# A change to a kernel

A Trainium2 kernel in raw Bass. Each change is traced through the code before it is run; then its result is given, and at the end why.

## The inputs

From the reference program:

~~~python
D_MODEL = 1024
BATCH = 1
SEQ = 512
DEPTH = 1
CHUNK = 64
MIX_WIDTH = D_MODEL
ATTN_WIDTH = MIX_WIDTH // 2
N_HEADS = 8
HEAD_DIM = ATTN_WIDTH // N_HEADS
POOL_WIDTH = MIX_WIDTH - ATTN_WIDTH
POOL_WINDOWS = (2, 4, 8, 16)
N_POOL_GROUPS = len(POOL_WINDOWS)
POOL_GROUP = POOL_WIDTH // N_POOL_GROUPS
IN_WIDTH = 3 * ATTN_WIDTH + N_HEADS + POOL_WIDTH
D_FF = -(-(8 * D_MODEL) // (3 * 256)) * 256
Q_BLOCK = 128
EPS = 1e-6
DEPTH_2 = 2
ROPE_THETA = 500000.0
NORM_EPS = 1e-6
N_MIXERS = 2
DA_HEADS = 8
DA_HEAD_DIM = D_MODEL // (2 * DA_HEADS)
DA_ROT = DA_HEAD_DIM // 4
MLA_HEADS = 16
MLA_Q_RANK = 384
MLA_KV_RANK = 256
MLA_NOPE = 64
MLA_ROPE = 32
MLA_V = 64
FFN_HIDDEN = 2816
CONV_WIDTH = 3
N_DA_LAYERS = (DEPTH_2 + N_MIXERS - 1) // N_MIXERS
N_MLA_LAYERS = DEPTH_2 // N_MIXERS
_drawn_inputs = setup_inputs
def setup_inputs(seed=0):
    out = dict(first_inputs(seed))
    for name, value in second_inputs(seed + 1).items():
        if name != "x":
            out[name + "_2"] = value
    return out
def setup_inputs(seed=0):
    import zlib
    import numpy as np
    out = dict(_drawn_inputs(seed))
    spreads = {}
    factors = {'attn_norm_g_2': 4.182,
     'ffn_norm_g_2': 6.633,
     'da_lam_q1_2': 8.0,
     'da_subln_g_2': 7.915,
     'mla_q_norm_g_2': 21.463,
     'mla_kv_norm_g_2': 23.728,
     'ffn_conv_b_2': 6.418,
     'final_norm_g_2': 32.286}
    for name, (base, spread) in spreads.items():
        noise = np.random.default_rng([zlib.crc32(name.encode()), seed]).standard_normal(out[name].shape)
        drawn = base * np.exp(spread * noise) if base else spread * noise
        out[name] = __import__('jax').numpy.asarray(drawn.astype(out[name].dtype))
    for name, factor in factors.items():
        out[name] = (out[name] * factor).astype(out[name].dtype)
    return out
~~~

## The kernel

This version passes the check below. Parts that the changes do not touch are left out, as marked.

~~~python
from contextlib import ExitStack
import concourse.bass as bass
from concourse import mybir
P = 128
S = 512
D = 1024
SLOT = 1024
FW = 528
EPS = 1e-6
PARTS = (range(0, 4), range(4, 8), range(8, 11))
BIG = float(2.0 ** 100)
F32 = mybir.dt.float32
# ... lines 13 to 16 left out
C_ID, C_MA, C_MC, C_ONE = 0, 128, 256, 384
# ... lines 18 to 23 left out
V_N1, V_N2, V_FG, V_AN, V_FN, V_PS, V_QN, V_KN, V_SL, V_CV = 0, 8, 16, 24, 40, 56, 60, 63, 65, 66
V_END = 66 + 352
LN_EXP = "natural_log_exp_and_others"
NT, NFS, NB, NRAW, NSP = 34, 9, 8, 2, 3
STN = 8
WAIT = "wait"
SIGNALS = {
# ... lines 31 to 37 stand in the diff
    "diag": {"dve": 1}, "over": {"pe": 1}, "over_copy": {"act": 1},
    "tok_qk": {"act": 1}, "tok_q": {"act": 1}, "tok_k": {"act": 1}, "tok_lat": {"act": 1}, "tok_f": {"act": 1},
    "rope": {"pool": 3}, "heads": {"pe": 1},
    "key_row": {"act": 1}, "score": {"pe": 1}, "max": {"dve": 1}, "exp": {"act": 1},
    "p_one": {"dve": 2}, "p_two": {"dve": 4}, "turn": {"pe": 1}, "value": {"pe": 1},
    "o_sq": {"act": 1}, "o_copy": {"act": 1}, "o_scale": {"dve": 1},
    "gate_in": {"dve": 2}, "gate_exp": {"act": 2}, "gate_log": {"dve": 1}, "gate_sum": {"pe": 1},
    "gate_base": {"dve": 1}, "gate_rows": {}, "gate_cq": {"act": 1},
    "scaled": {"dve": 1}, "silu": {"act": 1}, "tap2": {"act": 1}, "tap1": {"dve": 1}, "tap0": {"dve": 1},
    "prod": {"dve": 1}, "u_zero": {"pool": 1}, "window": {"pool": 1}, "ramp": {"pool": 1}, "less": {"dve": 1},
    "fg_cols": {"dve": 1}, "settle": {"dve": 1}, "lam_in": {"dve": 1}, "lam_exp": {"act": 1}, "lam": {"dve": 3},
# ... lines 49 to 53 left out
        self.kind = kind
# ... lines 55 to 57 left out
    done = turned = False
# ... lines 59 to 62 left out
        self.i, self.free, self.ready = i, [], []
class Ring:
    def __init__(self, n):
        self.fr = [Slot(i) for i in range(n)]
    def get(self):
        s = self.fr.pop(0)
        s.ready = []
        return s
    def put(self, s, *done):
        s.free = list(done)
        self.fr.append(s)
class Engine:
    def __init__(self, e):
        self.e, self.past = e, {}
    def wait_ge(self, sem, count):
        if self.past.get(id(sem), 0) < count:
            self.past[id(sem)] = count
            self.e.wait_ge(sem, count)
def counts(items):
    out = []
    for x in items:
        if isinstance(x, list):
            out += counts(x)
        elif x is not None:
            out.append(x)
    return out
LAG = {"pe": 100.0, "act": 40.0, "dve": 40.0, "pool": 120.0}
HIDDEN = {"pe": 0.0, "act": 85.0, "dve": 80.0, "pool": 0.0}
PATIENCE = {"pe": 100.0, "act": 60.0, "dve": 60.0, "pool": 0.0}
def width_of(ap):
    n = 1
    for x in ap.shape[1:]:
        n *= x
    return n
def takes(kind, eng, f):
    def mm(n):
        return max(110.0, n / 2.19)
    def act(n, cols=0):
        return 170.0 + 93.0 * cols + 0.83 * n
    def dve(n):
        return 150.0 + 1.04 * n
# ... lines 104 to 109 stand in the diff
            return 3 * mm(512)
        if kind == "score":
            return (3 if f["gate"] is None else 4) * mm((f["i"] + 1) * P) + 62
        if kind == "value":
            return 3 * sum(mm(n * P) for n in range(1, 5))
        if kind == "turn":
            return 110.0 * (f["i"] + 1)
        if kind == "sums":
            return 450.0 * len(f["xs"])
        return {"gate_sum": 2500.0, "vec": 150.0}.get(kind, 440.0)
    if eng == "act":
        if kind in ("hi", "square"):
            return act(width_of(f["src"]), 0 if isinstance(f["scale"], float) else 1)
        if kind == "exp":
# ... lines 124 to 130 stand in the diff
        if kind == "lo":
            n = width_of(f["src"])
            return dve(n) if f["scale"] is None else 1.45 * dve(n) if f["src"].shape[0] == P and n == S else 1.1 * dve(n)
        if kind == "max":
            return dve(width_of(f["src"]))
        if kind == "p_one":
# ... lines 137 to 143 stand in the diff
        return 5000.0 if width_of(f["v1"]) == 256 else 2100.0
    return {"acc": 1595.0, "window": 1250.0, "kpe_copy": 1130.0, "k_zero": 520.0, "ramp": 220.0}.get(kind, 120.0)
def build(nc, a, out):
    with ExitStack() as ctx:
        def sb(name, shape, dt):
            return ctx.enter_context(nc.sbuf_tensor(name, shape, dt))
        def sem(name):
            return ctx.enter_context(nc.semaphore(name))
        XT = sb("XT", [P, 8, S], F32)
        RAW = sb("RAW", [P, NRAW, SLOT], F32)
        WH = sb("WH", [P, NSP, SLOT], F32R)
        WL = sb("WL", [P, NSP, SLOT], F32R)
        CN = sb("CN", [P, C_END], F32)
        RC = sb("RC", [P, 384], F32R)
        VEC = sb("VEC", [P, V_END], F32)
        TOK = sb("TOK", [P, 4, 672], F32)
        FS = sb("FS", [P, NFS, FW], F32)
        R = sb("R", [P, NT, S], F32R)
        KT = sb("KT", [P, 16, S], F32R)
        PT = sb("PT", [P, 2, 20 * P], F32R)
        SM = sb("SM", [P, 640], F32)
        BK = [ctx.enter_context(nc.psum_tensor(f"bk{i}", [P, S], F32)) for i in range(NB)]
        on = {f"{kind}_{eng}": sem(f"{kind}_{eng}") for kind, engs in SIGNALS.items() for eng in engs}
        s_raw = [sem(f"s_raw{i}") for i in range(NRAW)]
        s_x = [sem(f"s_x{i}") for i in range(4)]
        s_id, s_n1, s_cv, s_cn, s_st, s_tri, s_lm, s_c, s_fin = (sem(n) for n in (
            "s_id", "s_n1", "s_cv", "s_cn", "s_st", "s_tri", "s_lm", "s_c", "s_fin"))
        s_out = [sem(f"s_out{i}") for i in range(8)]
        IDN, ONES = CN[:, C_ID:C_ID + P], CN[:, C_ONE:C_ONE + P]
        IDR, MASK_C, MASK_H = RC[:, 0:P], RC[:, P:2 * P], RC[:, 2 * P:3 * P]
        def col(c):
            return VEC[:, c:c + 1]
        steps, made, newest = [], {}, {}
# ... lines 177 to 184 left out
        strands, ready_at, free_at = [], {}, dict.fromkeys(LAG, 0.0)
# ... lines 186 to 204 left out
        def step(kind, **fields):
            return kind, fields
# ... lines 207 to 214 left out
        serial, hot = [0], []
        def spawn(gen, rank=1):
            serial[0] += 1
            strands.append(Strand(gen, (rank, serial[0])))
            return strands[-1]
# ... lines 220 to 248 left out
        tiles, fsl, banks = Ring(NT), Ring(NFS), Ring(NB)
        taken = {"gemm": 0, "one": 0}
        cap = {"gemm": NB, "one": 4, "kept": 0}
        def bank(use="one"):
            while not banks.fr or taken[use] >= cap[use]:
                yield None
            taken[use] += 1
            b = banks.get()
            b.use = use
            return b
        def put_bank(b, *done):
            taken[b.use] -= 1
            banks.put(b, *done)
# ... lines 262 to 271 left out
        def fill(pair, n=0):
            while len(tiles.fr) < 2 + n:
                yield None
            pair.h, pair.l = tiles.get(), tiles.get()
            return pair
        queue = []
        def ticket():
            t = Group()
            queue.append(t)
            return t
        def fill_by(t, pairs):
            while queue[0] is not t:
                yield None
            for p in pairs:
                yield from fill(p, cap["kept"])
            queue.pop(0)
        def drop(pair, *done):
            tiles.put(pair.h, *done)
            tiles.put(pair.l, *done)
        def halves(dst_h, dst_l, src, after, scale=None, free=()):
            hi = yield step("hi", dst=dst_h, src=src, scale=1.0 if scale is None else scale, after=counts([*after, *free]))
            lo = yield step("lo", dst=dst_l, src=src, high=dst_h, scale=scale, after=[hi.act])
            return lo.dve
        def split_pair(pair, src, after, scale=None, rows=slice(0, P)):
            h, l = pair.h, pair.l
            lo = yield from halves(R[rows, h.i, :], R[rows, l.i, :], src, after, scale, h.free + l.free)
            pair.ready = [lo]
            return lo
        chunks = []
        def chunk(nk, width, *pieces):
            chunks.append((nk, width, pieces))
        def wap(w, r0, nk, c0, cw):
            return w[r0:r0 + nk * P, c0:c0 + cw].rearrange("(t p) c -> p t c", p=P)
        w_in, w_out = a["w_in"][0], a["w_out"][0]
        w_gate, w_up, w_down = a["w_gate"][0], a["w_up"][0], a["w_down"][0]
# ... lines 307 to 315 stand in the diff
                    chunk(n, 264, (0, wap(w, k * P, n, vo + g * 256, 256)), (256, wap(w, k * P, n, extra, 8)))
            else:
                for k in (0, 4):
                    chunk(4, 256, (0, wap(w, k * P, 4, vo + g * 256, 256)))
        def plan_rows(w, r0, nk):
            for c in (0, 512):
                for k in range(0, nk, 2):
                    chunk(2, 512, (0, wap(w, r0 + k * P, 2, c, 512)))
        def plan_last_rows(w, r0):
            for k in (0, 1):
                chunk(1, 1024, (0, wap(w, r0 + k * P, 1, 0, 1024)))
        def plan_ffn(part, pieces, down):
            for fb in PARTS[part]:
                for k in range(0, 8, 2):
# ... lines 330 to 336 stand in the diff
        plan_rows(w_out, 0, 2)
        chunk(4, 128, (0, a["w_pool"][0].rearrange("g c d -> c g d")))
        plan_rows(w_out, 512, 4)
        plan_last_rows(w_out, 256)
        for part in range(len(PARTS)):
            plan_ffn(part, ((w_gate, 0), (w_up, 0)), w_down)
        for g in range(4):
            plan_qk(qkv, g, 0, 1024)
# ... lines 345 to 352 left out
        for k in range(0, 8, 2):
            chunk(2, 512, (0, wap(m_in, k * P, 2, 0, 512)))
        for k in (0, 4):
            chunk(4, 160, (0, wap(m_in, k * P, 4, 512, 160)))
        for g in range(4):
# ... lines 358 to 361 left out
            chunk(2, 512, (0, wap(ukv, 0, 2, g * 512, 512)))
# ... lines 363 to 367 left out
        landed, lands, w_split, w_low, w_used = [], {}, {}, {}, {}
        raw_cnt = [0] * NRAW
        for n, (nk, width, pieces) in enumerate(chunks):
            raw_cnt[n % NRAW] += 16 * len(pieces)
            landed.append(raw_cnt[n % NRAW])
        at, wires = [0], [0.0]
        def coming(n, t):
            nk, width, _ = chunks[n]
            wires[0] = max(wires[0], t) + nk * width * P * 4 / 190.0
            ready_at[id(s_raw[n % NRAW]), landed[n]] = wires[0] + 2500.0
        def high_weights(which):
            for n in which:
# ... lines 380 to 392 stand in the diff
                    coming(n + NRAW, at_time(lo.dve))
        def weights():
            n = at[0]
            at[0] += 1
            while n not in w_low:
                yield None
            return n, chunks[n][0], w_low[n].dve
        def newest_use():
            return w_used[at[0] - 1]
        def gemm_f(X, nk_total, nm, evict, m0=0):
            bk, k = [None] * nm, 0
            while k < nk_total:
                n, nk, split = yield from weights()
                xs = [X[k + j] for j in range(nk)]
                while any(x.ready is None for x in xs):
                    yield None
                for m in range(nm):
                    if bk[m] is None:
                        bk[m] = yield from bank("gemm")
# ... lines 412 to 418 left out
        def gemm_t(X, nk_total, width, evict):
            bk, k = [None] * 4, 0
            while k < nk_total:
                n, nk, split = yield from weights()
# ... lines 423 to 425 left out
                for t in range(4):
                    if bk[t] is None:
                        bk[t] = yield from bank("gemm")
                    st = yield step("gemm_t", n=n, t=t, bank=bk[t].i, width=width, xs=[(x.h.i, x.l.i) for x in xs], start=k == 0,
                                    stop=k + nk == nk_total, after=counts([split, *[x.ready for x in xs], *(bk[t].free if k == 0 else [])]))
                    if t == 3:
                        w_used[n] = st.pe
                    if k + nk == nk_total:
                        spawn(evict(t, bk[t], st.pe))
                k += nk
        def root(x, n, inv_d, after):
            v, l, y, c, o = (small(n) for _ in range(5))
            st = yield step("root_in", x=x, v=v, inv_d=inv_d, after=counts(after))
# ... lines 439 to 441 left out
        class Norm:
            rooted = spread = b = None
            shut, uses, squared = False, 0, None
            def __init__(self, g=0, split=True, cols=None, sq_cols=None, bc=True, inv_d=1.0 / D, scaled=False):
                self.inv_d, self.bcast, self.scaled = inv_d, bc, scaled
                self.cols, self.sq_cols, self.g, self.split = cols, sq_cols, g, split
                self.sums = [None, None]
# ... lines 449 to 456 stand in the diff
                    spawn(self.square(f, 1), 2)
            def make(self, f):
                yield from fill(self.X[f])
                sc = self.cols[:, f:f + 1] if self.cols is not None else col(self.g + f)
                yield from split_pair(self.X[f], XT[:, f, :], x_done[f], sc)
            def square(self, f, which):
                sc = 1.0 if which == 0 else self.sq_cols[:, f:f + 1]
                s = yield from fslot()
                sq = yield step("square", dst=FS[:, s.i, 0:S], src=XT[:, f, :], scale=sc, after=counts([x_done[f], s.free]))
                self.squared = sq.act
                if self.sums[which] is None:
                    self.sums[which] = (s, sq.act)
                else:
# ... lines 470 to 473 left out
                    st = yield step("acc", acc=FS[:, acc.i, 0:S], x=FS[:, s.i, 0:S], after=counts([before, sq.act]))
                    self.sums[which] = (acc, st.pool)
                    fsl.put(s, st.pool)
                self.whole[which] += 1
            def total(self):
                r = self
                n = 2 if r.sq_cols is not None else 1
# ... lines 481 to 528 left out
        x_done = [[] for _ in range(8)]
# ... lines 530 to 542 left out
        def last_residual(O, nxt):
            ws, add = [], add_x(nxt)
            for ms in (range(6), range(6, 8)):
                bk = {}
                for k in (0, 1):
                    if len(ws) == k:
                        ws.append((yield from weights()))
                    n, _, split = ws[k]
                    while O[k].ready is None:
                        yield None
                    for m in ms:
                        if k == 0:
                            bk[m] = yield from bank("gemm")
                        st = yield step("gemm_f", n=n, m=m, bank=bk[m].i, xs=[(O[k].h.i, O[k].l.i)], start=k == 0, stop=k == 1,
                                        after=counts([split, O[k].ready, *(bk[m].free if k == 0 else [])]))
                        if k == 1:
                            spawn(add(m, bk[m], st.pe))
                    if m == 7:
                        w_used[n] = st.pe
            for pair in O:
                drop(pair, newest_use())
        def landing(s, t):
            ready_at[id(s), 16] = t
            return (s, 16)
# ... lines 567 to 606 stand in the diff
            put_bank(b, st.act)
            flags.vec = True
        def constants():
            while any(x.ready is None for x in N.X):
                yield None
            yield from vectors(V_N2, 66)
            fsl.put(stg[0], newest["act"])
            yield step("consts", after=[(s_cn, 16)])
            flags.consts = True
            b = yield from bank()
            st = yield step("cvec", bank=b.i, src=FS[0:88, stg[1].i, 0:4 * P], after=counts(b.free))
# ... lines 618 to 630 stand in the diff
        def turn_heads(c0, width, n, after, ups, put):
            b = yield from bank()
            st = yield step("heads", bank=b.i, c0=c0 + n * width, width=width, after=counts([b.free, after]))
            ups.append(st.pe)
            done = yield from put(n, BK[b.i], st.pe)
            put_bank(b, *done)
        def q_tiles(rows, Q):
            def put(n, bank, done):
                lo = yield from split_pair(Q[n], bank[0:rows, :], [done], rows=slice(0, rows))
                return [lo]
            return put
        def k_tiles(base):
            def put(n, bank, done):
                parts, his = [(base + (2 * n + x) * 2, slice(64 * x, 64 * x + 64)) for x in (0, 1)], []
                for i, r in parts:
                    st = yield step("hi", dst=KT[r, i, :], src=bank[r, :], scale=1.0, after=counts([done, kfree[i], kfree[i + 1]]))
                    his.append(st.act)
                for (i, r), hi in zip(parts, his):
                    st = yield step("lo", dst=KT[r, i + 1, :], src=bank[r, :], high=KT[r, i, :], scale=None, after=[hi])
                    kready[i] = [st.dve]
                return [st.dve]
            return put
        def k_tiles64(base):
            def put(n, bank, done):
                i = base + 2 * n
                while i not in lat.k:
                    yield None
                lo = yield from halves(KT[0:64, i, :], KT[0:64, i + 1, :], bank[0:64, :], [done], None, kfree[i] + kfree[i + 1])
                kready[i] = [lo, lat.k[i]]
                return [lo]
            return put
        def attention(groups, kind, lag):
# ... lines 663 to 667 left out
            state.scored = state.turned = state.headed = 0
            state.halves = {}
            def key_rows(G, h, u):
                while u > state.scored + 2 or not (flags.consts and G.gated) or not tiles.fr:
# ... lines 672 to 741 left out
            def values(n):
# ... lines 743 to 747 left out
                pair = G.O[h if kind == "da" else h // 2]
# ... lines 749 to 762 left out
                O = BK[b.i]
# ... lines 764 to 782 left out
                else:
                    rows = slice(64 * odd, 64 * odd + 64)
# ... lines 785 to 825 left out
        def qkv_group(G, g, N, kind, spent, prior=None, before=None, between=None):
# ... lines 827 to 889 left out
        def gates():
# ... lines 891 to 908 left out
            cut = yield from split_pair(c, BK[b.i][0:8, :], [st.pe], rows=slice(0, 8))
# ... lines 910 to 966 left out
        def mix():
            n, nk, split = yield from weights()
# ... lines 969 to 1040 left out
        def settle(N):
# ... lines 1042 to 1047 left out
        def lam_sums():
            s = yield from fslot()
            emit("lam_load", i=s.i, after=counts(s.free))
            ready_at[id(s_lm), 64] = free_at["dve"] + 4000.0
            ls, subg = small(4), small(1)
            st = yield step("lam_in", i=s.i, ls=ls, after=[(s_lm, 64)])
            fsl.put(s, st.dve)
            st = yield step("lam_exp", ls=ls, after=[st.dve])
            st = yield step("lam", ls=ls, subg=subg, after=[st.act])
            for G in Gs:
                G.nlam, G.subg = ls[:, 3:4], subg
# ... lines 1059 to 1119 left out
        def mla_group(G, g, prior, before):
# ... lines 1121 to 1165 left out
            for n in range(4):
                spawn(turn_k(n))
                spawn(turn_q(n))
# ... lines 1169 to 1173 left out
            if g == 3:
                for pair in CX:
                    drop(pair, newest_use())
        fgg = small(8)
        def products():
            cap["gemm"], cap["kept"] = 5, 3
            spawn(gates(), 0)
            yield from qkv_group(A0, 0, N, "fg", False)
            attention([A0, A1], "fg", 2)
            yield from qkv_group(A1, 1, N, "fg", False, A0)
# ... lines 1184 to 1189 stand in the diff
            yield from residual(MX, 4)
            N2 = Norm(g=V_N2)
            spawn(gates_over())
            cap["gemm"] = 6
            yield from last_residual(A1.O, N2)
            st = yield step("fg_cols", dst=fgg, after=[])
            cap["gemm"], cap["kept"] = NB, 0
            last = Group()
            def da_norm():
                last.n = Norm(cols=fgg, sq_cols=VEC[:, V_FG:V_FG + 8])
                return last.n
# ... lines 1201 to 1207 stand in the diff
                prior, before = (Gs[g - 1] if g else A1), (Gs[g - 2] if g > 1 else None)
                yield from qkv_group(Gs[g], g, ND, "da", g == 3, prior, before, first_part() if g == 2 else None)
            for g in (1, 2):
                yield from till(Gs[g])
                yield from residual(Gs[g].O, 2)
            N3 = Norm(g=V_FN)
            cap["gemm"] = 6
            yield from last_residual(Gs[3].O, N3)
            cap["gemm"] = NB
# ... lines 1217 to 1221 left out
            cap["gemm"] = 5
            for f in range(5):
                spawn(turn_lat(f), 0)
            spawn(latents(), 0)
# ... lines 1226 to 1255 left out
        def one_out(NL, t, c, g):
# ... lines 1257 to 1259 left out
            st = yield step("out_scale", dst=FS[:, o.i, 0:S], bank=b.i, r=NL.r[:, t:t + 1], g=FS[:, g.i, 0:S],
                            after=counts([st.pe, o.free, NL.rooted]))
            put_bank(b, st.dve)
            emit("out_store", t=t, c=c, src=FS[:, o.i, 0:S], after=[st.dve])
            fsl.put(o, (s_out[2 * t + c], 16))
        spawn(products(), 3)
        run()
        assert at[0] == len(chunks)
        def sync_program(e):
            w = Engine(e)
            def load(n):
                nk, width, pieces = chunks[n]
                dst = RAW[:, n % NRAW, 0:nk * width].rearrange("p (t c) -> p t c", c=width)
                for o, src in pieces:
                    e.dma_start(dst[:, :, o:o + src.shape[2]], src).then_inc(s_raw[n % NRAW], 16)
            x = a["x"][0]
            xq = x.rearrange("(t p) c -> p t c", p=P)
# ... lines 1277 to 1284 stand in the diff
            for name in ("norm1_g", "norm2_g", "final_g", "attn_norm_g_2", "ffn_norm_g_2", "pool_scale", "mla_q_norm_g_2",
                         "mla_kv_norm_g_2", "da_subln_g_2"):
                v = a[name].rearrange("(t p) -> t p", p=P) if name == "final_g" else a[name].rearrange("l (t p) -> (l t) p", p=P)
                if r0:
                    e.dma_start(FS[r0:r0 + v.shape[0], stg[0].i, 0:P], v).then_inc(s_st, 16)
                r0 += v.shape[0]
# ... lines 1291 to 1297 left out
            for st in steps:
                if st.kind == "load":
                    w.wait_ge(*st.of.dve)
                    load(st.n)
# ... lines 1302 to 1307 left out
                elif st.kind == "gate_rows":
                    for done in st.after:
                        w.wait_ge(*done)
                    for r0, src, dst in st.rows:
                        e.dma_start(FS[r0:29 + r0:4, dst, 0:S], R[0:8, src, :].bitcast(F32)).then_inc(s_c, 16)
# ... lines 1313 to 1317 left out
                elif st.kind == "fin_load":
                    for done in st.after:
                        w.wait_ge(*done)
                    for c in (0, 1):
                        src = a["final_norm_g_2"][512 * c:512 * c + 512].partition_broadcast(P)
                        e.dma_start(FS[:, st.at[c], 0:S], src).then_inc(s_fin, 16)
# ... lines 1324 to 1330 left out
        def tensor_program(e):
# ... lines 1332 to 1339 left out
            for st in steps:
                k = st.kind
                if k == "gemm_f":
# ... lines 1343 to 1347 left out
                    for j, (xh, xl) in enumerate(st.xs):
                        mm = three(BK[st.bank][:, :], wh[:, j, m:m + P], wl[:, j, m:m + P], R[:, xh, :], R[:, xl, :],
                                   st.start and j == 0, st.stop and j == top)
                    mm.then_inc(on["gemm_f_pe"], 1)
                elif k == "gemm_t":
                    for done in st.after:
                        w.wait_ge(*done)
                    nk, width, _ = chunks[st.n]
                    t, top = slice(st.t * P, st.t * P + P), len(st.xs) - 1
                    wh, wl = (x[:, st.n % NSP, 0:nk * width].rearrange("p (t c) -> p t c", c=width) for x in (WH, WL))
                    dst = BK[st.bank][:, 0:st.width]
                    for j, (xh, xl) in enumerate(st.xs):
                        e.matmul(dst, R[:, xh, t], wh[:, j, :], start=st.start and j == 0, stop=False)
                        e.matmul(dst, R[:, xl, t], wh[:, j, :], start=False, stop=False)
                        mm = e.matmul(dst, R[:, xh, t], wl[:, j, :], start=False, stop=st.stop and j == top)
                    mm.then_inc(on["gemm_t_pe"], 1)
                elif k == "mix":
                    for done in st.after:
# ... lines 1366 to 1371 stand in the diff
                    for t in range(4):
                        mm = turn(BK[st.bank][:, t * P:t * P + P], st.src[t])
                    mm.then_inc(on["x_turn_pe"], 1)
                elif k == "vec":
                    for done in st.after:
                        w.wait_ge(*done)
                    turn(BK[st.bank][:, 0:st.hi], st.src, CN[0:st.hi, C_ID:C_ID + st.hi]).then_inc(on["vec_pe"], 1)
                elif k == "cvec":
# ... lines 1380 to 1382 left out
                    for n in range(4):
                        mm = turn(BK[st.bank][:, 88 * n:88 * n + 88], st.src[:, n * P:n * P + P], CN[0:88, C_ID:C_ID + 88])
                    mm.then_inc(on["cvec_pe"], 1)
# ... lines 1386 to 1388 left out
                elif k == "sums":
                    for done in st.after:
                        w.wait_ge(*done)
                    for n, x in enumerate(st.xs):
                        for t in range(4):
                            mm = e.matmul(BK[st.bank][:, 4 * n + t:4 * n + t + 1], x[:, t * P:t * P + P], ONES[:, 0:1],
                                          start=True, stop=True)
                    mm.then_inc(on["sums_pe"], 1)
                elif k == "over":
                    for done in st.after:
                        w.wait_ge(*done)
                    for t in range(4):
                        mm = e.matmul(BK[st.bank][:, t * P:t * P + P], ONES, st.src[:, t * P:t * P + P], start=True, stop=True)
                    mm.then_inc(on["over_pe"], 1)
                elif k == "heads":
                    for done in st.after:
                        w.wait_ge(*done)
                    for t in range(4):
                        mm = turn(BK[st.bank][0:st.width, t * P:t * P + P], TOK[:, t, st.c0:st.c0 + st.width])
                    mm.then_inc(on["heads_pe"], 1)
# ... lines 1409 to 1421 left out
                elif k == "turn":
                    for done in st.after:
                        w.wait_ge(*done)
                    for j in range(st.i + 1):
                        o = (st.i - j if st.odd else j) * P
                        mm = turn(BK[st.bank][:, o:o + P], st.src[:, j * P:j * P + P])
                    mm.then_inc(on["turn_pe"], 1)
                elif k == "value":
                    for done in st.after:
                        w.wait_ge(*done)
                    for j, (vh, vl, o) in enumerate(st.vs):
                        g0, n = (5 * (3 - j) if st.odd else 6 * j + 1) * P, (4 - j) * P
                        mm = three(BK[st.bank][:, j * P:S], R[:, vh, o:o + P], R[:, vl, o:o + P], PT[:, 0, g0:g0 + n],
                                   PT[:, 1, g0:g0 + n], j == 0, j == 3)
                    mm.then_inc(on["value_pe"], 1)
                elif k == "gate_sum":
# ... lines 1438 to 1440 left out
                    for n in range(4):
                        mm = e.matmul(BK[st.bank][0:8, n * P:S], st.lf[:, 8 * n:8 * n + 8], st.tri[:, 0:S - n * P],
                                      start=n == 0, stop=n == 3)
                    mm.then_inc(on["gate_sum_pe"], 1)
                elif k == "out_turn":
                    for done in st.after:
                        w.wait_ge(*done)
                    for f in range(4):
                        mm = turn(BK[st.bank][:, f * P:f * P + P], XT[:, 4 * st.c + f, st.t * P:st.t * P + P])
                    mm.then_inc(on["out_turn_pe"], 1)
        def vector_program(e):
# ... lines 1452 to 1454 left out
            for st in steps:
# ... lines 1456 to 1462 left out
                elif k == "lo":
                    for done in st.after:
                        w.wait_ge(*done)
                    high = st.high.bitcast(F32)
                    if st.scale is None:
                        e.tensor_tensor(st.dst, st.src, high, ALU.subtract).then_inc(on["lo_dve"], 1)
                    else:
                        times_add(st.dst, st.src, st.scale, high, ALU.mult, ALU.subtract).then_inc(on["lo_dve"], 1)
                elif k == "add":
                    for done in st.after:
                        w.wait_ge(*done)
                    e.tensor_tensor(XT[:, st.m, :], BK[st.bank][:, :], XT[:, st.m, :], ALU.add).then_inc(on["add_dve"], 1)
                elif k == "x_copy_v":
                    for done in st.after:
                        w.wait_ge(*done)
                    e.tensor_copy(XT[:, st.f, :], BK[st.bank][:, :]).then_inc(on["x_copy_v_dve"], 1)
# ... lines 1479 to 1483 left out
                elif k == "root_in":
                    for done in st.after:
                        w.wait_ge(*done)
                    e.tensor_scalar(st.v, st.x, st.inv_d, EPS, ALU.mult, ALU.add).then_inc(on["root_in_dve"], 1)
                elif k == "root_out":
# ... lines 1489 to 1494 left out
                    e.tensor_scalar(st.c, st.c, -0.5, 1.5, ALU.mult, ALU.add).then_inc(on["root_out_dve"], 1)
# ... lines 1496 to 1519 left out
                elif k == "max":
                    for done in st.after:
                        w.wait_ge(*done)
                    e.tensor_reduce(st.dst, st.src, AX.X, ALU.max, negate=True).then_inc(on["max_dve"], 1)
# ... lines 1524 to 1529 left out
                elif k == "p_two":
# ... lines 1531 to 1538 left out
                    times_add(st.p1, st.p1, st.rz[:, 0:1], st.p2, ALU.mult, ALU.add).then_inc(on["p_two_dve"], 1)
# ... lines 1540 to 1543 left out
                elif k == "gate_in":
# ... lines 1545 to 1548 left out
                    e.tensor_tensor(z3, f3, st.bf.unsqueeze(1).to_broadcast([P, 4, 8]), ALU.add).then_inc(on["gate_in_dve"], 1)
# ... lines 1550 to 1555 left out
                elif k == "gate_base":
                    for done in st.after:
                        w.wait_ge(*done)
                    e.tensor_scalar(st.dst, XT[:, 0, :], 0.0, CN[:, st.c:st.c + 1], ALU.mult, ALU.add).then_inc(on["gate_base_dve"], 1)
# ... lines 1560 to 1563 left out
                elif k == "tap1":
                    for done in st.after:
                        w.wait_ge(*done)
                    times_add(st.dst, st.src, st.c, st.dst, ALU.mult, ALU.add).then_inc(on["tap1_dve"], 1)
                elif k == "tap0":
                    for done in st.after:
                        w.wait_ge(*done)
                    times_add(st.dst, st.src, st.c, st.dst, ALU.mult, ALU.add).then_inc(on["tap0_dve"], 1)
# ... lines 1572 to 1581 left out
                elif k == "settle":
                    for done in st.after:
                        w.wait_ge(*done)
                    times_add(XT[:, st.f, :], XT[:, st.f, :], col(V_FG + st.f), st.bc, ALU.mult, ALU.mult).then_inc(on["settle_dve"], 1)
# ... lines 1586 to 1592 left out
                elif k == "lam":
# ... lines 1594 to 1597 left out
                    e.tensor_scalar(st.ls[:, 3:4], st.ls[:, 2:3], -0.2, None, ALU.add).then_inc(on["lam_dve"], 1)
                    e.tensor_scalar(st.subg, col(V_SL), 0.8, None, ALU.mult).then_inc(on["lam_dve"], 1)
# ... lines 1600 to 1614 left out
        def scalar_program(e):
# ... lines 1616 to 1620 left out
            e.dma_start(FS[0:8, stg[0].i, 0:P], a["norm1_g"].rearrange("l (t p) -> (l t) p", p=P)).then_inc(s_n1, 16)
            e.preload_act_table_set(LN_EXP)
            for at_step, st in enumerate(steps):
                k = st.kind
                if k == "whi":
                    nk, width, _ = chunks[st.n]
                    r, s, m = st.n % NRAW, st.n % NSP, nk * width
                    w.wait_ge(s_raw[r], landed[st.n])
# ... lines 1629 to 1631 left out
                elif k == "hi":
                    for done in st.after:
                        w.wait_ge(*done)
                    e.activation(st.dst, st.src, ACT.Copy, scale=st.scale).then_inc(on["hi_act"], 1)
                elif k == "x_copy_a":
                    for done in st.after:
                        w.wait_ge(*done)
                    e.activation(XT[:, st.f, :], BK[st.bank][:, :], ACT.Copy).then_inc(on["x_copy_a_act"], 1)
                elif k == "vec":
                    w.wait_ge(*st.pe)
                    e.activation(VEC[:, st.lo:st.hi], BK[st.bank][:, st.lo:st.hi], ACT.Copy).then_inc(on["vec_act"], 1)
# ... lines 1643 to 1651 left out
                elif k == "square":
                    for done in st.after:
                        w.wait_ge(*done)
                    e.activation(st.dst, st.src, ACT.Square, scale=st.scale).then_inc(on["square_act"], 1)
                elif k == "root_exp":
# ... lines 1657 to 1660 left out
                    e.activation(st.y, st.l, ACT.Exp, scale=-0.5).then_inc(on["root_exp_act"], 1)
# ... lines 1662 to 1665 left out
                elif k == "tok_qk":
# ... lines 1667 to 1669 left out
                    e.activation(TOK[:, st.t, 256:512], BK[st.bank][:, 256:512], ACT.Copy, scale=st.rk).then_inc(on["tok_qk_act"], 1)
                elif k == "tok_q":
                    for done in st.after:
                        w.wait_ge(*done)
                    e.activation(TOK[:, st.t, 0:384], BK[st.bank][:, 0:384], ACT.Copy, scale=st.r).then_inc(on["tok_q_act"], 1)
                elif k == "tok_k":
# ... lines 1676 to 1678 left out
                    e.activation(dst, st.src, ACT.Copy, scale=st.r).then_inc(on["tok_k_act"], 1)
                elif k == "tok_lat":
# ... lines 1681 to 1683 left out
                    e.activation(dst, BK[st.bank][:, 0:st.width], ACT.Copy, scale=st.r).then_inc(on["tok_lat_act"], 1)
                elif k == "tok_f":
                    for done in st.after:
                        w.wait_ge(*done)
                    e.activation(st.dst, st.src, ACT.Copy, scale=st.r).then_inc(on["tok_f_act"], 1)
                elif k == "key_row":
# ... lines 1690 to 1692 left out
                    e.activation(st.dst, st.src, ACT.Copy, scale=sel).then_inc(on["key_row_act"], 1)
                elif k == "exp":
                    for done in st.after:
                        w.wait_ge(*done)
                    e.activation(st.dst, st.src, ACT.Exp, scale=1.0, bias=st.bias, accum_out=st.z).then_inc(on["exp_act"], 1)
# ... lines 1698 to 1701 left out
                elif k == "o_copy":
                    for done in st.after:
                        w.wait_ge(*done)
                    e.activation(st.dst, BK[st.bank][:, :], ACT.Copy, scale=st.scale).then_inc(on["o_copy_act"], 1)
                elif k == "gate_exp":
                    for done in st.after:
                        w.wait_ge(*done)
                    e.activation(st.e1, st.e1, ACT.Exp, scale=-1.0).then_inc(on["gate_exp_act"], 1)
# ... lines 1710 to 1721 left out
                elif k == "tap2":
                    for done in st.after:
                        w.wait_ge(*done)
                    e.activation(st.dst, st.src, ACT.Identity, scale=st.scale, bias=st.bias).then_inc(on["tap2_act"], 1)
# ... lines 1726 to 1739 left out
        def gpsimd_program(e):
            w = Engine(e)
            before = None
            for st in steps:
                k = st.kind
                if k == "k_zero":
                    e.memset(KT[st.lo:st.lo + 64, st.i, :].bitcast(F32), 0.0).then_inc(on["k_zero_pool"], 1)
# ... lines 1747 to 1751 left out
                elif k == "acc":
                    for done in st.after:
                        w.wait_ge(*done)
                    e.tensor_tensor(st.acc, st.acc, st.x, ALU.add).then_inc(on["acc_pool"], 1)
                elif k == "rope":
# ... lines 1757 to 1765 left out
                    e.tensor_tensor(st.v2, st.v2, st.t1, ALU.add).then_inc(on["rope_pool"], 1)
# ... lines 1767 to 1770 left out
                elif k == "window":
                    for done in st.after:
                        w.wait_ge(*done)
                    e.tensor_tensor(st.dst, st.x, st.y, ALU.add).then_inc(on["window_pool"], 1)
# ... lines 1775 to 1778 left out
                elif k == "kpe_copy":
# ... lines 1780 to 1782 left out
                    e.tensor_copy(KT[64:96, st.i:st.i + 2, :], KT[64:96, 0:2, :].bitcast(F32)).then_inc(on["kpe_copy_pool"], 1)
# ... lines 1784 to 1836 left out
~~~

## The check

Each version is built for the chip and then run in the instruction-level simulator with its race detector on. The run must end, and the outputs must be finite and agree with the reference within bounds. A version can fail by a data race, a semaphore race, a deadlock, NaN or inf, wrong values, a read of memory that it has not written, or a refusal by the build. The simulator fills memory that was never written with NaN and refuses most reads of bytes that still belong to an earlier tile. The race detector takes semaphore waits and drains, with what follows from them, as order. Queue order serves between TensorE's matmuls and transposes, except in the row-tile case below; on another engine it does not order a compute instruction's write after an earlier compute instruction's read, whatever the distance. It also counts as data races, when nothing orders them, two engines on one PSUM bank and 32-partition quadrant, reads included; two matmuls from different row tiles of one tiling mode into one bank and quadrant; and two Pool instructions in which different Q7 cores both read or both write the same 16 partitions, the cores being counted from each operand's start partition. A wait on an engine's compute instruction covers its earlier compute instructions. Most reads of SBUF or PSUM bytes last written under another tensor's name are refused, padding included.

## Change 1, to the kernel above

~~~diff
--- before.py
+++ after.py
@@ -31,7 +31,7 @@
     "load": {}, "tri_load": {}, "bf_load": {}, "lam_load": {}, "fin_load": {}, "out_store": {},
     "whi": {"act": 1}, "wlo": {"dve": 1}, "hi": {"act": 1}, "lo": {"dve": 1},
     "gemm_f": {"pe": 1}, "gemm_t": {"pe": 1}, "mix": {"pe": 1}, "add": {"dve": 1},
-    "x_turn": {"pe": 1}, "x_copy_a": {"act": 1}, "x_copy_v": {"dve": 1},
+    "warm": {"pe": 1}, "x_turn": {"pe": 1}, "x_copy_a": {"act": 1}, "x_copy_v": {"dve": 1},
     "vec": {"pe": 1, "act": 1}, "cvec": {"pe": 1, "act": 1}, "consts": {"act": 1}, "k_zero": {"pool": 1},
     "square": {"act": 1}, "acc": {"pool": 1}, "sums": {"pe": 1}, "root_in": {"dve": 1}, "root_exp": {"act": 2}, "root_out": {"dve": 4},
     "eighth": {"dve": 1}, "both_in": {"dve": 2}, "both_out": {"dve": 2},
@@ -104,6 +104,8 @@
     if eng == "pe":
         if kind == "gemm_f":
             return 3 * len(f["xs"]) * mm(512)
+        if kind == "warm":
+            return mm(512)
         if kind == "gemm_t":
             return 3 * len(f["xs"]) * mm(f["width"])
         if kind == "mix":
@@ -124,7 +126,9 @@
             return act(width_of(f["src"]), 1) + 290
         if kind == "tok_lat":
             return act(f["width"], 1)
-        return {"whi": 1060.0, "tap2": 805.0, "silu": 625.0, "tok_qk": 890.0, "tok_q": 584.0, "tok_k": 482.0, "o_copy": 683.0,
+        if kind == "whi":
+            return 210.0 + 0.83 * f["m"]
+        return {"tap2": 805.0, "silu": 625.0, "tok_qk": 890.0, "tok_q": 584.0, "tok_k": 482.0, "o_copy": 683.0,
                 "key_row": 710.0, "root_exp": 450.0, "lat_sq": 660.0, "consts": 510.0, "vec": 220.0, "cvec": 470.0, "tok_f": 270.0,
                 "gate_exp": 500.0, "lam_exp": 210.0}.get(kind, 600.0)
     if eng == "dve":
@@ -137,7 +141,9 @@
             return 190.0 + 230 + 0.54 * width_of(f["p"])
         if kind == "p_two":
             return 420.0 + 440 + 1.55 * width_of(f["p1"])
-        return {"wlo": 1273.0, "add": 682.0, "tap1": 743.0, "tap0": 743.0, "settle": 745.0, "diag": 880.0, "root_in": 165.0,
+        if kind == "wlo":
+            return 175.0 + 1.07 * f["m"]
+        return {"add": 682.0, "tap1": 743.0, "tap0": 743.0, "settle": 745.0, "diag": 880.0, "root_in": 165.0,
                 "root_out": 760.0, "both_in": 370.0, "both_out": 370.0, "eighth": 170.0, "lam_in": 500.0, "lam": 500.0,
                 "gate_in": 400.0, "gate_log": 190.0, "kv_mean": 170.0, "q_root": 170.0, "fg_cols": 160.0}.get(kind, 690.0)
     if kind == "rope":
@@ -307,9 +313,11 @@
         qkv, da_o = a["da_w_qkv_2"][0], a["da_w_o_2"][0]
         m_in, uq, ukv, m_o = a["mla_w_in_2"][0], a["mla_w_uq_2"][0], a["mla_w_ukv_2"][0], a["mla_w_o_2"][0]
         up2, dn2 = a["ffn_w_up_2"], a["ffn_w_down_2"]
-        def plan_qk(w, g, qo, ko):
-            for k in range(0, 8, 2):
-                chunk(2, 512, (0, wap(w, k * P, 2, qo + g * 256, 256)), (256, wap(w, k * P, 2, ko + g * 256, 256)))
+        def plan_qk(w, g, qo, ko, nks=(2, 2, 2, 2)):
+            k = 0
+            for n in nks:
+                chunk(n, 512, (0, wap(w, k * P, n, qo + g * 256, 256)), (256, wap(w, k * P, n, ko + g * 256, 256)))
+                k += n
         def plan_v(w, g, vo, extra):
             if extra:
                 for k, n in ((0, 3), (3, 3), (6, 2)):
@@ -330,7 +338,7 @@
                     chunk(2, 512, *[(256 * n, wap(w, k * P, 2, o + 256 * fb, 256)) for n, (w, o) in enumerate(pieces)])
             plan_rows(down, PARTS[part][0] * 256, 2 * len(PARTS[part]))
         for g in (0, 1):
-            plan_qk(w_in, g, 0, 512)
+            plan_qk(w_in, g, 0, 512, (2, 2, 2, 2) if g else (1, 1, 2, 2, 2))
             plan_v(w_in, g, 1024, 1536 if g == 0 else 0)
         for k in range(0, 8, 2):
             chunk(2, 512, (0, wap(w_in, k * P, 2, 1544, 512)))
@@ -380,13 +388,13 @@
                 while n >= NSP and n - NSP not in w_used or n >= NRAW and n not in lands:
                     yield None
                 free = [w_used[n - NSP]] if n >= NSP else []
-                w_split[n] = yield step("whi", n=n, after=[(s_raw[n % NRAW], landed[n]), *free])
+                w_split[n] = yield step("whi", n=n, m=chunks[n][0] * chunks[n][1], after=[(s_raw[n % NRAW], landed[n]), *free])
         def low_weights(which):
             for n in which:
                 while n not in w_split:
                     yield None
                 st = w_split[n]
-                lo = w_low[n] = yield step("wlo", n=n, after=[st.act])
+                lo = w_low[n] = yield step("wlo", n=n, m=chunks[n][0] * chunks[n][1], after=[st.act])
                 if n + NRAW < len(chunks):
                     emit("load", n=n + NRAW, of=lo)
                     lands[n + NRAW] = True
@@ -449,8 +457,8 @@
                 self.whole = [0, 0]
                 self.X = [Pair() for _ in range(8)] if split else []
                 spawn(self.total(), 0)
-            def feed(self, f):
-                if self.split:
+            def feed(self, f, made=False):
+                if self.split and not made:
                     spawn(self.make(f))
                 spawn(self.square(f, 0), 2)
                 if self.sq_cols is not None:
@@ -567,40 +575,51 @@
         stg = [fsl.get() for _ in range(2)]
         xs2 = [fsl.get() for _ in range(4)]
         k_zeros = [emit("k_zero", lo=64 if hh % 2 == 0 else 0, i=s * 8 + hh * 2 + x).pool
-                   for s in range(2) for hh in range(4) for x in range(2)]
+                   for s in range(2) for hh in (1, 0, 3, 2) for x in range(2)]
         kfree = [[k_zeros[-1]] for _ in range(16)]
         kready = [None] * 16
         tok_free = []
         assert [x.i for x in xs2] == list(range(xs2[0].i, xs2[0].i + 4))
         for q in range(4):
-            landing(s_x[q], (5000.0, 8500.0, 12000.0, 13500.0)[q])
-        coming(0, 1700.0)
-        coming(1, 5500.0)
+            landing(s_x[q], (5000.0, 7800.0, 9300.0, 10800.0)[q])
+        landing(s_n1, 4000.0)
+        coming(0, 0.0)
+        coming(1, 0.0)
+        ready_at[id(s_raw[0]), landed[0]], ready_at[id(s_raw[1]), landed[1]] = 5700.0, 6400.0
+        wires[0] = 9000.0
         N = Norm(g=V_N1, scaled=True)
         flags = Group()
         flags.consts = flags.vec = flags.conv = False
+        def warm():
+            st, i = None, 2
+            b = yield from bank("gemm")
+            while not made.get("gemm_t_pe", 0):
+                st = yield step("warm", bank=b.i, i=i, after=[k_zeros[0]])
+            kfree[i].append(st.pe)
+            put_bank(b, st.pe)
         def x_in(f):
             c = f // 4
-            while c and not flags.vec:
-                yield None
             b = yield from bank()
             src = [TOK[:, t, f * P:f * P + P] if c == 0 else FS[:, xs2[t].i, (f - 4) * P:(f - 3) * P] for t in range(4)]
-            st = yield step("x_turn", bank=b.i, src=src, after=counts([b.free, (s_x[f // 2], 16)]))
+            turned = yield step("x_turn", bank=b.i, src=src, after=counts([b.free, (s_x[f // 2], 16)]))
             if f < 4:
-                tok_free.append(st.pe)
+                tok_free.append(turned.pe)
             if f == 7:
                 for x in xs2:
-                    fsl.put(x, st.pe)
-            if f % 2:
-                st = yield step("x_copy_a", f=f, bank=b.i, after=[st.pe])
-                x_done[f] = [st.act]
-            else:
-                st = yield step("x_copy_v", f=f, bank=b.i, after=[st.pe])
-                x_done[f] = [st.dve]
-            put_bank(b, *x_done[f])
+                    fsl.put(x, turned.pe)
+            spawn(x_copy(f, b, turned.pe))
             while not flags.vec:
                 yield None
-            N.feed(f)
+            yield from fill(N.X[f])
+            cut = yield from split_pair(N.X[f], BK[b.i][:, :], [turned.pe], col(V_N1 + f))
+            while not x_done[f]:
+                yield None
+            put_bank(b, cut, *x_done[f])
+            cap["one"] = 4
+        def x_copy(f, b, turned):
+            st = yield step("x_copy_a" if f % 2 else "x_copy_v", f=f, bank=b.i, after=[turned])
+            x_done[f] = [st.act if f % 2 else st.dve]
+            N.feed(f, made=True)
         def vectors(lo, hi):
             b = yield from bank()
             st = yield step("vec", bank=b.i, src=FS[0:hi, stg[0].i, 0:P], lo=lo, hi=hi, after=counts([b.free, (s_n1 if lo == 0 else s_st, 16 if lo == 0 else 128)]))
@@ -618,13 +637,15 @@
             put_bank(b, st.act)
             fsl.put(stg[1], st.act)
             flags.conv = True
+        spawn(vectors(0, V_N2), 0)
+        spawn(warm(), 4)
+        cap["one"] = 3
         for f in range(8):
-            spawn(x_in(f), 0)
-        spawn(vectors(0, V_N2), 0)
+            spawn(x_in(f), 0 if f < 2 else 0.6)
         spawn(constants(), 1)
-        spawn(high_weights(range(1)), 0)
-        spawn(low_weights(range(1)), 0)
-        hot += [spawn(high_weights(range(1, len(chunks))), 2), spawn(low_weights(range(1, len(chunks))), 2)]
+        spawn(high_weights(range(2)), 0)
+        spawn(low_weights(range(2)), 0)
+        hot += [spawn(high_weights(range(2, len(chunks))), 2), spawn(low_weights(range(2, len(chunks))), 2)]
         ptfree = [[], []]
         ST = small(STN * 8)
         kset = [0]
@@ -1184,6 +1205,7 @@
             yield from gemm_f(N.X, 8, 4, ev_pool(N))
             N.free_x(newest_use())
             N.shut = True
+            spawn(lam_sums())
             yield from till(A0)
             yield from residual(A0.O, 2)
             yield from mix()
@@ -1201,7 +1223,6 @@
             yield from ffn(N2, value_plain, da_norm)
             ND = last.n
             spawn(settle(ND))
-            spawn(lam_sums())
             cap["gemm"] = 5
             attention(Gs, "da", 3)
             for g in range(4):
@@ -1277,8 +1298,8 @@
             second = FS[:, xs2[0].i:xs2[0].i + 4, :]
             e.dma_start(TOK[:, :, 0:256], xq[:, :, 0:256]).then_inc(s_x[0], 16)
             load(0)
+            load(1)
             e.dma_start(TOK[:, :, 256:512], xq[:, :, 256:512]).then_inc(s_x[1], 16)
-            load(1)
             e.dma_start(second[:, :, 0:256], xq[:, :, 512:768]).then_inc(s_x[2], 16)
             e.dma_start(second[:, :, 256:512], xq[:, :, 768:1024]).then_inc(s_x[3], 16)
             r0 = 0
@@ -1366,6 +1387,10 @@
                         w.wait_ge(*done)
                     wh, wl = (x[:, st.n % NSP, st.m * P:st.m * P + P] for x in (WH, WL))
                     three(BK[st.bank][:, :], wh, wl, R[:, st.x[0], :], R[:, st.x[1], :], True, True).then_inc(on["mix_pe"], 1)
+                elif k == "warm":
+                    for done in st.after:
+                        w.wait_ge(*done)
+                    e.matmul(BK[st.bank][:, :], KT[0:64, st.i, 0:P], KT[0:64, st.i, :], start=True, stop=True).then_inc(on["warm_pe"], 1)
                 elif k == "x_turn":
                     for done in st.after:
                         w.wait_ge(*done)
~~~

### Trace

1. Inventory, in diff order.
- `SIGNALS` gains `warm_pe`.
- `takes` gets a `warm` cost, and costs for `whi`/`wlo` from `f["m"]`.
- `plan_qk` takes `nks`; group 0 uses (1,1,2,2,2).
- The `whi`/`wlo` steps carry `m`.
- `Norm.feed` gets `made`.
- The `k_zeros` order becomes hh in (1,0,3,2).
- Estimated arrival times change.
- `warm()` is new: PE, one "gemm" bank, reads KT slot 2.
- `x_in` cuts N.X[f] straight from the PSUM bank, and `x_copy` becomes a separate strand writing XT.
- `cap["one"]` is 3 at first, then 4. Spawn order and ranks change.
- `lam_sums` moves earlier.
- `load(1)` moves before the second x load. The PE branch `warm` is added.

2. Chunks. Group 0 covers k = 0, 1, 2-3, 4-5, 6-7, which is 8 tiles, as `gemm_t` with nk_total 8 needs. Chunks 0 and 1 have width 512 and nk 1, so 512 elements of a 1024 slot. All later indices shift by one, but `landed`, `n % NRAW` and `n % NSP` are computed from the list. `load(0)` and `load(1)` go to RAW 0 and RAW 1, 32 increments each, on separate semaphores. `wlo` 0 emits load 2 and `wlo` 1 emits load 3. The two range(2) strands and the range(2, ...) strands together cover every chunk once. Consistent.

3. Does `warm` read written bytes? `k_zeros[0]` is s=0, hh=1, x=0: lo=0 because hh is odd, i=0+2+0=2. It zeroes KT[0:64, 2, :]. The warm matmul reads KT[0:64, 2, 0:P] and KT[0:64, 2, :] after that count. Bytes written, same tensor name. The output is 128 partitions by 512 fp32, exactly one bank, `start=True`.
   - The first later writer: `k_tiles(0)` with n=0, x=1 writes KT[64:128, 2], the other half, and waits `kfree[2]`, which holds the warm count anyway. Each `kfree` entry is its own list, so the append touches only slot 2.
   - `k_zeros[-1]` is still the newest Pool count, so waiting on it covers all sixteen whatever the order.

4. Does `warm` need `b.free`? It omits it. Eight banks are fresh at the start; `vectors`, `warm` and up to two `x_in` strands take four of them, so its slot should have an empty free list if strands are first advanced before any bank returns. The driver's lines are left out. Nothing reads the warm output, and `put_bank(b, st.pe)` passes the count on. It ends once `made` shows a gemm_t, which needs only one bank for t=0. With `cap["gemm"]` at 5, warm plus four gemm_t banks fits.

5. Can the banks deadlock? `x_in` now holds its bank while waiting for `flags.vec`, and `vectors` needs a "one" bank. With cap 3, three `x_in` strands could starve it. But `vectors(0, V_N2)` is spawned first at rank 0, before `x_in(0)` and `x_in(1)` at rank 0 and the rest at 0.6, so by rank and serial it asks first. `constants` waits for the N.X `ready`, and needs nothing that `x_in` waits for. `fill` needs tiles only: 16 of 34 for X. No cycle on printed lines.

6. `x_in` and the bank, now with two consumers. Old path: `x_turn`, one copy out on ACT or DVE, then `put_bank`; `make` split from XT after `x_done[f]`. Only one engine read the bank. New path: `spawn(x_copy(f, b, turned.pe))`, whose step has `after=[turned]` alone, and beside it `split_pair(N.X[f], BK[b.i][:, :], [turned.pe], col(V_N1 + f))`. The latter issues `hi` on ACT after `turned.pe` plus tile frees, and `lo` on DVE after `hi.act`. Three reads of one bank over all 128 partitions.

7. Question: what orders the copy against `hi`, for even f? Take f=0.
   - ACT: wait x_turn_pe, `hi` reads BK[b].
   - DVE: wait x_turn_pe, `x_copy_v` reads BK[b].
   - Then DVE `lo` waits hi_act.

   By these waits the copy is ordered with `hi` if it stands behind `lo` in the DVE queue, after the hi_act wait. If it stands before, neither side waits for the other: `hi` has no DVE count of this copy. The cost model gives `hi` 170+93+0.83*512 = 688 ns, so `lo` becomes ready about 700 ns after the turn, while the copy is ready at once. `PATIENCE` on DVE is 60. An idle DVE therefore takes the copy first. Unordered.

8. For odd f, f=1: `x_copy_a` and `hi` are both on ACT, `lo` is on DVE after `hi.act`. If the copy precedes `hi`, the wait on `hi.act` covers it. If `hi` goes first, `x_copy_a` and `lo` read the bank with nothing between them. `x_in` has rank 0 (0.6 from f=2) and `x_copy` has rank 1, both ready on the same count, so `hi` is favoured and the copy lands next to `lo`. Unordered again.

9. Is a read beside a read harmless? The Trainium skill's PSUM page states the opposite: ScalarE-read with VectorE-read in one bank × quadrant raises `PSUM_COLLISION`, and colliding reads return wrong data. The check counts it as a data race too. Disjoint quadrants do not apply, since both operands span all partitions. `k_tiles` does overlap `hi` and `lo` work, but on rows 0:64 against 64:128, which are different quadrants.

10. Could another wait supply the order? The tile frees of N.X are empty on the first fill. `square` waits for `x_done[f]` on ACT but has rank 2 and is fed only after the copy step is made, so it does not precede `hi` by need. By these steps' own waits alone, all four even f would need the copy behind `lo` and all four odd f the copy before `hi`; the same ranks cannot favour both. `put_bank(b, cut, *x_done[f])` protects only the next owner of the bank. The strand driver's lines are left out; no printed line adds waits.

11. Remaining places. `lam_sums` moved earlier: it waits s_lm 64, then lam_in, lam_exp, lam in a chain; V_SL lies below 66 and comes from the second `vec`, before this point. `hi` reads `col(V_N1 + f)` on ACT after ACT's `vec`; the lines after that activation are left out, and the old `make` read the same columns under `flags.vec`. XT is written by `x_copy`, and `square` waits for it.

12. Weighing. The chunk split, warm matmul, bank caps and lam move hold on printed lines. The twin reads of the x_turn bank by ACT and DVE have no order between them for either parity under the scheduler's own ranks and costs. The forecast is a data race by PSUM bank conflict, early in the x transposes.

Verdict before the run: it fails with a data race (chance of passing: 7 in 100).

### Result

The version failed with a data race.

~~~text
PsumBankConflict: PSUM bank conflict (core 0): Activation READ(bk1) and the earlier DVE READ(bk1) both use PSUM bank 1, partitions 0-31, and nothing orders them: the earlier instruction is DVE instruction #1 and engine Activation is only synchronized with DVE instructions through #0.
Prior Instruction I-11066 : DVE TensorCopy wait:S[x_turn_pe]>=1 out=[dt.float32@XT_set:[[4096, 128], [1, 512]]] in=[dt.float32@bk1_set:[[512, 128], [1, 512]]]  update:S[x_copy_v_dve]++1
Current Instruction I-15181 : ACT Activation wait:S[x_turn_pe]>=1 out=[dt.float32r@R_set+6144:[[17408, 128], [1, 512]]] in=[dt.float32@bk1_set:[[512, 128], [1, 512]], 0, dt.float32@VEC_set:[[418, 128], [1, 1]], 0] func=ActivationFunctionType.Copy  update:S[hi_act]++1
~~~

## Trying a fix

Steps 6 to 8 found it. The Prior I-11066 is `x_copy_v` and the Current I-15181 is `hi`, both reading bk1 after x_turn_pe>=1 alone. Copy, then `hi`, then `lo` orders both parities. `warm` likewise omits `b.free`, and is mended.

~~~diff
--- before.py
+++ after.py
@@ -595,5 +595,5 @@
             b = yield from bank("gemm")
             while not made.get("gemm_t_pe", 0):
-                st = yield step("warm", bank=b.i, i=i, after=[k_zeros[0]])
+                st = yield step("warm", bank=b.i, i=i, after=counts([b.free, k_zeros[0]]))
             kfree[i].append(st.pe)
             put_bank(b, st.pe)
@@ -612,7 +612,7 @@
                 yield None
             yield from fill(N.X[f])
-            cut = yield from split_pair(N.X[f], BK[b.i][:, :], [turned.pe], col(V_N1 + f))
             while not x_done[f]:
                 yield None
+            cut = yield from split_pair(N.X[f], BK[b.i][:, :], [turned.pe, *x_done[f]], col(V_N1 + f))
             put_bank(b, cut, *x_done[f])
             cap["one"] = 4
~~~

For even f, `hi` now waits for the DVE copy and `lo` for `hi`; for odd f, `hi` waits for the ACT copy and `lo` follows through hi_act. No two reads of the bank stay unordered. `x_copy` needs nothing from `x_in` after the turn, so no cycle arises. The risk is a second fault that the first one hid, in the moved `lam_sums`, the new chunks or the left-out driver. A pass is likely. Chance of passing: 77 in 100.

The patched version passed the check.

The run confirms that copy, `hi`, `lo` satisfies the detector; the patched version was not run on a chip. It cures the fault and keeps the cut from the bank, but for even f gives up the overlap of copy and `hi`. For odd f the new wait is between two ACT reads; what fixes their order ahead of `lo` is the `while not x_done[f]` loop, moved before `split_pair`. The `b.free` added to `warm` was not tested alone, so the run does not prove it needed.

## Why change 1 failed

The deciding rule is in the stated check: two engines on one bank and quadrant need an order, reads included. The Trainium skill's PSUM page says the same of the hardware. Before the change a single copy read each x_turn bank, and `make` split from XT after `x_done[f]`, so no second reader existed.

A chip would likely be harmed: both reads become ready on one count, and that page reports ScalarE-read with VectorE-read raising `PSUM_COLLISION` and mostly returning wrong data. Not run on a chip.

The trace in hindsight. The forecast was right, and by the real cause. Step 7 decided it, and its 688 ns recounts correctly. Step 5 has one false phrase: `constants` "needs nothing that `x_in` waits for". It takes "one" banks through `vectors` and for `cvec`, and `x_in` waits for such banks; no cycle follows, because it starts only once all eight N.X are ready, when every `x_in` has its bank. Step 8's odd-f pair, `x_copy_a` against `lo`, was not shown by a run; the patched version orders it as well. Which strand goes first in steps 7 and 8, and bank freshness in step 4, rested on left-out driver lines; the message confirms the even case. The patched version passes the check with the chunk split, bank caps and `lam_sums` move as the change made them, and with the warm matmul given `b.free`. That closes the doubts about the first three for the simulator, but does not show whether `warm` was safe without that count.

To carry over. When a change lets a second consumer read a PSUM bank directly, check that every pair of accesses by different engines to one bank and quadrant, reads included, is ordered by waits or drains, directly or by what follows from them; a shared wait on the producing matmul orders neither reader against the other.
